# A change to a kernel

A Trainium2 kernel in raw Bass. Each change is traced through the code before it is run; then its result is given, and at the end why.

## The inputs

From the reference program:

~~~python
D_MODEL = 1024
BATCH = 1
SEQ = 512
DEPTH = 1
POOL_WIDTH = D_MODEL // 2
POOL_WINDOWS = (2, 4, 8, 16)
POOL_GROUPS = len(POOL_WINDOWS)
POOL_GROUP_DIM = POOL_WIDTH // POOL_GROUPS
SSM_WIDTH = D_MODEL // 2
SSM_GROUP_DIM = 16
SSM_GROUPS = SSM_WIDTH // SSM_GROUP_DIM
SSM_STATE = 64
N_BRANCHES = 2
IN_WIDTH = POOL_WIDTH + SSM_WIDTH + N_BRANCHES * D_MODEL
MEM_LEN = 256
X_HEADS = 4
X_HEAD_DIM = D_MODEL // X_HEADS
N_EXPERT_GROUPS = 4
EXPERTS_PER_GROUP = 4
N_EXPERTS = N_EXPERT_GROUPS * EXPERTS_PER_GROUP
TOP_K_IN_GROUP = 2
D_EXPERT = 512
RMS_EPS = 1e-6
DT_MIN = 1e-3
DT_MAX = 1e-1
kernel_name = "hybrid_pool_s5_xattn_hmoe"
~~~

The reference program's inputs, by name, type and shape:

~~~text
x: float32 [1, 512, 1024]
mem: float32 [1, 256, 1024]
norm_mix: float32 [1, 1024]
w_in: float32 [1, 1024, 3072]
pool_w: float32 [1, 4, 128, 128]
pool_scale: float32 [1, 512]
ssm_a_re: float32 [1, 32, 64]
ssm_a_im: float32 [1, 32, 64]
ssm_log_dt: float32 [1, 32]
ssm_b_re: float32 [1, 32, 64, 16]
ssm_b_im: float32 [1, 32, 64, 16]
ssm_c_re: float32 [1, 32, 16, 64]
ssm_c_im: float32 [1, 32, 16, 64]
ssm_d: float32 [1, 512]
glu_w: float32 [1, 512, 512]
glu_b: float32 [1, 512]
br_pool: float32 [1, 512, 1024]
br_ssm: float32 [1, 512, 1024]
w_out: float32 [1, 1024, 1024]
norm_x: float32 [1, 1024]
norm_mem: float32 [1, 1024]
x_wq: float32 [1, 1024, 1024]
x_wkv: float32 [1, 1024, 2048]
x_wo: float32 [1, 1024, 1024]
norm_ffn: float32 [1, 1024]
router_g_w: float32 [1, 1024, 4]
router_g_b: float32 [1, 4]
router_e_w: float32 [1, 1024, 4, 4]
router_e_b: float32 [1, 4, 4]
exp_w1: float32 [1, 16, 1024, 512]
exp_w3: float32 [1, 16, 1024, 512]
exp_w2: float32 [1, 16, 512, 1024]
norm_final: float32 [1024]
~~~

## The kernel

This version passes the check below. Parts that the changes do not touch are left out, as marked.

~~~python
import math
from contextlib import ExitStack
import concourse.bass as bass
from concourse import mybir
from concourse.alu_op_type import AluOpType as ALU
P = 128
SEQ, D, MEM = 512, 1024, 256
NT, KD, MT = SEQ // P, D // P, MEM // P
HALF = 512
POOL_G, SSM_G, SSM_C, SSM_N = 4, 32, 16, 64
LCH = 8
NCH = SEQ // LCH
SUP = 8
HEADS, HD = 4, 256
NE, F = 16, 512
CAP = 96
N_OVER = (2 * SEQ) // CAP
N_TILES = NE + N_OVER
SLOTS = N_TILES * CAP
RING = 6
RAW = 3
PADT = 16
EPS = 1e-6
BANKS = 8
def bass_hybrid_decoder_layer(nc: bass.Bass, x, mem, norm_mix, w_in, pool_w, pool_scale, ssm_a_re, ssm_a_im,
# ... lines 26 to 30 left out
    ACT, AX = mybir.ActivationFunctionType, mybir.AxisListType
    ctx = ExitStack()
    with ctx:
        places = {}
        def sb(name, shape, dt=f32):
            places[name] = -(-nc.sbuf_base // 32) * 32
            return ctx.enter_context(nc.sbuf_tensor(name, shape, dt))
        def sem(name):
            return ctx.enter_context(nc.semaphore(name))
# ... lines 40 to 48 left out
        before = sb("before", [P, P])
# ... lines 50 to 58 left out
        def rounded(name, shape):
            return nc.alloc_sbuf_tensor_at(name + "_r", shape, f32r, offset=places[name])
# ... lines 61 to 88 left out
        W = G_lo.rearrange("p (g x s j) -> p g x s j", g=SSM_G, x=2, s=SUP)
# ... lines 90 to 117 left out
        zp = areg[:, 2048:].rearrange("p (k t) -> p k t", k=POOL_G)
# ... lines 119 to 121 left out
        memT, mem_hi, mem_lo = (r.rearrange("p (k t) -> p k t", k=KD) for r in (memreg[:, :], ring_r[5][:, 0:2048], memreg_r[:, :]))
# ... lines 123 to 126 left out
        AR = areg
        def ar(at, n):
            return AR[:, at:at + n]
# ... lines 130 to 159 left out
        zsT = [greg[:, 2048 + 768 * a:2048 + 768 * a + KD * CAP].rearrange("p (k t) -> p k t", k=KD) for a in range(2)]
        silu = [greg[:, 3584 + 384 * a:3584 + 384 * a + 4 * CAP] for a in range(2)]
        hid = [greg[:, 4352 + 384 * a:4352 + 384 * a + 4 * CAP].rearrange("p (k t) -> p k t", k=4) for a in range(2)]
        hid_hi, hid_lo = ([greg_r[:, at_ + 384 * a:at_ + 384 * a + 4 * CAP].rearrange("p (k t) -> p k t", k=4) for a in range(2)]
                          for at_ in (7168, 4352))
        ysb = [greg[0:CAP, 5120 + D * a:5120 + D * (a + 1)] for a in range(2)]
        yg1, yg2 = ([r[:, 2048 * a + c * D:2048 * a + (c + 1) * D] for r in (kvreg, greg) for a in range(2)] for c in range(2))
        bank = [ctx.enter_context(nc.psum_tensor(f"bank{i}", [P, HALF], f32)) for i in range(BANKS)]
        kern_d = nc.dram_tensor("kern_d", [SSM_G, SSM_C, 15 * SSM_C], f32, kind="Internal").ap()
        z_d = nc.dram_tensor("z_d", [SEQ, D], f32, kind="Internal").ap()
        inv_d = nc.dram_tensor("inv_d", [SLOTS, 1], i32, kind="Internal").ap()
        y_d = nc.dram_tensor("y_d", [SLOTS, D], f32, kind="Internal").ap()
# ... lines 172 to 177 left out
        psum_filled, act_drained, dve_drained = sem("psum_filled"), sem("act_drained"), sem("dve_drained")
# ... lines 179 to 186 left out
        mem_rounded, mem_split = sem("mem_rounded"), sem("mem_split")
# ... lines 188 to 198 left out
        xg_used, zs_ready, up_done, gate_done = sem("xg_used"), sem("zs_ready"), sem("up_done"), sem("gate_done")
        w2_hi, w2_lo, hid_exact, hid_rounded = (sem(n) for n in ("w2_hi", "w2_lo", "hid_exact", "hid_rounded"))
        silu_ready, hid_ready, down_done = sem("silu_ready"), sem("hid_ready"), sem("down_done")
# ... lines 202 to 208 left out
        ORDER = []
        def jobs(name, n, engine):
            ORDER.extend((name, i, engine) for i in range(n))
# ... lines 212 to 234 left out
        ROWS = [((0, 1), None), ((2, 3), 0), ((4, 6), 1), ((5,), None), ((7,), 2), ((), 3)]
# ... lines 236 to 257 left out
        AT = {(n, i): k for k, (n, i, _) in enumerate(ORDER)}
# ... lines 259 to 262 left out
        def filled(name, i):
            return AT[name, i] + 1
        def drained(name, i):
            e, n = at[AT[name, i]]
            return (act_drained if e == "act" else dve_drained), n
        def bank_of(name, i):
            return bank[AT[name, i] % BANKS]
        wcol = lambda w, c: w[0, :, HALF * c:HALF * (c + 1)].rearrange("(k p) n -> p k n", p=P)
        FRONT = [("v", wcol(w_in, 1), ("v", 3)), ("z", wcol(w_in, 0), ("zp", 3)),
# ... lines 272 to 281 left out
        NF = len(FRONT)
        CH = {n: i for i, (n, _, _) in enumerate(FRONT)}
        front_loads = [16 * sum(1 for i in range(NF) if i % RAW == s and FRONT[i][0] != "toep") for s in range(RING)]
        def loaded(name):
            c = CH[name]
            if name == "toep":
                return toep_loaded, 16 * LCH
            return slot_loaded[c % RAW], 16 * sum(1 for i in range(c % RAW, c + 1, RAW) if FRONT[i][0] != "toep")
        def chunk(name, k, of=ring):
            return of[CH[name] % RAW][:, 0:(k * D if k == 4 and name != "glu" else k * HALF)].rearrange("p (k n) -> p k n", k=k)
        SPLIT = ["k0", "k1", "v0", "v1", "g0", "g1", "g2", "g3", "bp", "bs", "o0", "o1", "q0", "q1", "w0", "w1"]
        def hi_slot(name):
            return RAW + SPLIT.index(name) % 2
        def parts(name, k):
            return ring_r[hi_slot(name)][:, :].rearrange("p (k n) -> p k n", k=k), chunk(name, k, ring_r)
        def expert_slot(e, c):
            return 3 * e + c
        def expert_chunk(slot, k):
            return ring[slot][:, :].rearrange("p (k n) -> p k n", k=k)
# ... lines 301 to 304 left out
        def _(sp):
            for t in range(NT):
                sp.dma_start(h[:, t, :], x[0, P * t:P * (t + 1), :]).then_inc(x_loaded[t], 16)
            for c, (name, src, _) in enumerate(FRONT):
# ... lines 309 to 329 left out
                sp.dma_start(dst, src).then_inc(slot_loaded[c % RAW], 16)
            def load_expert(e, a, used, order=(0, 1, 2)):
                for c in order:
                    if used:
                        sp.wait_ge(*used[c])
                    s = expert_slot(a, c)
                    src = (w13[c] if c < 2 else w2v)[bass.ds(e, 1)].rearrange("e p k n -> p (e k) n")
                    sp.dma_start(expert_chunk(s, 8 if c < 2 else 4), src).then_inc(slot_loaded[s], 16)
            load_expert(0, 0, [(psum_filled, filled(*job)) for job in (("wo2", 6), ("wo2", 7), ("q", 7))], (2, 0, 1))
            load_expert(1, 1, [(psum_filled, filled("wo2", 7))] * 3)
            with sp.Fori(1, NE // 2) as i:
                for a in range(2):
                    load_expert(2 * i + a, a, [(up_done, 2 * i + a - 1), (gate_done, 2 * i + a - 1),
                                               (down_done, 4 * i + 2 * a - 2)])
            sp.wait_ge(tiles_ready, 1)
            n_over = sp.value_load(tile_i[0:1, N_OVER:N_OVER + 1], min_val=0, max_val=N_OVER)
            with sp.If(n_over > 0):
                with sp.Fori(0, n_over) as k:
                    ex = sp.value_load(tile_i[0:1, bass.ds(k, 1)], min_val=0, max_val=NE - 1)
                    sp.wait_ge(down_done, 2 * NE)
                    sp.wait_ge(o_down, k + 1)
                    for c in range(3):
                        src = (w13[c] if c < 2 else w2v)[bass.ds(ex, 1)].rearrange("e p k n -> p (e k) n")
                        sp.dma_start(expert_chunk(c, 8 if c < 2 else 4), src).then_inc(o_w, 16)
                sp.nop()
            with sp.Else():
# ... lines 356 to 362 left out
        def _(pool):
# ... lines 364 to 381 left out
            pool.dma_start(kern_d.rearrange("g c x -> (g c) x")[:, 0:7 * SSM_C].rearrange("(p r) x -> p r x", p=P),
                           zeros.rearrange("p (r x) -> p r x", r=4)).then_inc(zero_stored, 16)
            pool.dma_start(inv_d.rearrange("(p r) o -> p (r o)", p=CAP), zeros[0:CAP, 0:N_TILES].bitcast(i32)).then_inc(inv_zeroed, 16)
            for gi in range(POOL_G):
                w = 2 << gi
                for c in range(w - 1):
                    pool.memset(cntinv[:, gi, c:c + 1], 1.0 / (c + 1))
                ins = pool.memset(cntinv[:, gi, w - 1:], 1.0 / w)
            ins.then_inc(counts_ready, 1)
            for c in range(2):
                pool.wait_ge(mem_rounded, c + 1)
                pool.tensor_tensor(out=mem_lo[:, 4 * c:4 * c + 4, :], in0=memT[:, 4 * c:4 * c + 4, :], in1=mem_hi[:, 4 * c:4 * c + 4, :],
                                   op=ALU.subtract).then_inc(mem_split, 1)
            for name in ("k0", "k1", "v0", "v1"):
                for c in range(2):
                    half = slice(2048 * c, 2048 * (c + 1))
                    s_ = CH[name] % RAW
                    pool.wait_ge(weight_hi, 2 * SPLIT.index(name) + c + 1)
                    pool.tensor_tensor(out=ring_r[s_][:, half], in0=ring[s_][:, half], in1=ring_r[hi_slot(name)][:, half],
                                       op=ALU.subtract).then_inc(kv_lo, 1)
            pool.wait_ge(psum_filled, filled("mix", 3))
            pool.dma_start(rw[:, :, 0:4], router_g_w[0].rearrange("(k p) n -> p k n", p=P)).then_inc(router_loaded, 16)
            pool.dma_start(rw[:, :, 4:20], router_e_w[0].rearrange("(k p) g n -> p k (g n)", p=P)).then_inc(router_loaded, 16)
            pool.wait_ge(psum_filled, filled("bs", 7))
            pool.dma_start(h, x[0].rearrange("(t p) d -> p t d", p=P)).then_inc(h_loaded, 16)
            pool.wait_ge(ys_ready, 4)
            pool.dma_start(gain_ffn, norm_ffn.partition_broadcast(P).rearrange("p a d -> p (a d)")).then_inc(gains_loaded, 16)
            pool.dma_start(gain_fin, norm_final.partition_broadcast(P)).then_inc(gains_loaded, 16)
            pool.wait_ge(psum_filled, filled("q", 7))
            pool.dma_start(rb[:, 0:4], router_g_b.partition_broadcast(P).rearrange("p a n -> p (a n)")).then_inc(gains_loaded, 16)
# ... lines 412 to 427 left out
            def gather(e, a):
                pool.tensor_copy(idx_one[:, :], idx_first[:, bass.ds(e, 1)] if not isinstance(e, int) else idx_first[:, e:e + 1]).then_inc(idx_ready, 1)
                pool.wait_ge(idx_ready, e + 1)
                pool.sem_inc(pool_tick, 1)
                pool.indirect_dma_start(out=xg[a], out_offset=None, in_=z_d,
                                        in_offset=bass.IndirectOffsetOnAxis(ap=idx_one[:, :], axis=0)).then_inc(gathered[a], 16)
# ... lines 434 to 474 left out
        def _(act):
# ... lines 476 to 480 left out
            def link(ins):
                steps[0] += 1
                ins.then_inc(act_step, 1)
                act.wait_ge(act_step, steps[0])
# ... lines 485 to 492 left out
            for t in range(NT):
                act.wait_ge(x_rstd, t // 2 + 1)
                act.activation(h[:, t, :], h[:, t, :], ACT.Copy, scale=rs_x[:, t:t + 1]).then_inc(x_normed, 1)
            act.dma_start(cload[:, :, 0:64], ssm_c_re[0].rearrange("(t g) c n -> (g c) t n", t=4)).then_inc(ssmb_loaded, 16)
            act.dma_start(cload[:, :, 64:128], ssm_c_im[0].rearrange("(t g) c n -> (g c) t n", t=4)).then_inc(ssmb_loaded, 16)
# ... lines 498 to 504 left out
            def v_drained(lo, hi):
                for m in range(lo, hi):
                    act.wait_ge(psum_filled, filled("v", m))
                    act.activation(vT[:, m, :], bank_of("v", m)[:, :], ACT.Copy).then_inc(act_drained, 1)
            v_drained(0, 2)
            act.wait_ge(psum_filled, filled("cT", 0))
            b = bank_of("cT", 0)
            act.activation(Cy[0:64], b[0:64, :], ACT.Copy)
            act.activation(Cy[64:128], b[64:128, :], ACT.Copy, scale=-1.0)
            act.activation(Cw[0:64], b[64:128, :], ACT.Copy, scale=-1.0)
            act.activation(Cw[64:128], b[0:64, :], ACT.Copy, scale=-1.0).then_inc(act_drained, 1)
            v_drained(2, 4)
            act.wait_ge(mem_loaded, 16)
            for t in range(MT):
                act.activation(msq[:, t, :], mem_tok[:, t, :], ACT.Square, scale=1 / 32, accum_out=ss_m[:, t:t + 1]).then_inc(mem_squared, 1)
            act.wait_ge(mem_squared, MT)
            for m in range(4):
                act.wait_ge(psum_filled, filled("zp", m))
                act.activation(zp[:, m, PADT:], bank_of("zp", m)[:, :], ACT.Copy).then_inc(act_drained, 1)
            def round_weights(name):
                j = SPLIT.index(name)
                act.wait_ge(*loaded(name))
                if j >= 2:
                    act.wait_ge(psum_filled, filled(*FRONT[CH[SPLIT[j - 2]]][2]))
                for c in range(2):
                    half = slice(2048 * c, 2048 * (c + 1))
                    act.activation(ring_r[hi_slot(name)][:, half], ring[CH[name] % RAW][:, half], ACT.Copy).then_inc(weight_hi, 1)
            round_weights("k0")
            for c in range(2):
                act.wait_ge(*drained("memT", 2 + c))
                act.activation(mem_hi[:, 4 * c:4 * c + 4, :], memT[:, 4 * c:4 * c + 4, :], ACT.Copy).then_inc(mem_rounded, 1)
            for q in range(8):
                act.wait_ge(psum_filled, filled("bT", q))
                act.activation(bpow_m[:, 4 * q:4 * q + 4, :], bank_of("bT", q)[:, :].rearrange("p (g m) -> p g m", g=4),
                               ACT.Copy).then_inc(act_drained, 1)
            for q in range(8):
                act.wait_ge(psum_filled, filled("kern", q))
                act.activation(kern_sb[:, 4 * q:4 * q + 4, :], bank_of("kern", q)[0:SSM_C, :].rearrange("p (g m) -> p g m", g=4),
                               ACT.Copy).then_inc(act_drained, 1)
            act.wait_ge(*drained("kern", 7))
            act.dma_start(kern_d[:, :, 7 * SSM_C:].rearrange("g c x -> c g x"), kern_sb).then_inc(kern_stored, 16)
            round_weights("k1")
            act.wait_ge(pool_diff, POOL_G)
            for l in range(LCH):
                act.wait_ge(psum_filled, filled("vl", l))
                act.activation(vj[:, :, LCH - 1 - l, :], bank_of("vl", l)[0:NCH, :].rearrange("p (g c) -> p g c", g=SSM_G),
                               ACT.Copy).then_inc(act_drained, 1)
            act.wait_ge(kern_stored, 16)
            for q in range(4):
                act.wait_ge(psum_filled, filled("vch", q))
                act.activation(vch[:, 8 * q:8 * q + 8, :], bank_of("vch", q)[:, :].rearrange("p (g q) -> p g q", g=8),
                               ACT.Copy).then_inc(act_drained, 1)
            for q in range(4):
                act.wait_ge(psum_filled, filled("st", q))
# ... lines 559 to 561 left out
                act.activation(hin[0:64, gs, 1, :], b[64:128], ACT.Copy, scale=-1.0)
                act.activation(hin[64:128, gs, 1, :], b[0:64], ACT.Copy).then_inc(act_drained, 1)
            act.wait_ge(cols_loaded, 80)
            for g_ in range(4):
                act.wait_ge(psum_filled, filled("mix", g_))
                act.activation(ypT[:, g_, :], bank_of("mix", g_)[:, :], ACT.Copy, scale=pscale[:, g_:g_ + 1]).then_inc(act_drained, 1)
            for m in range(4):
                if m == 2:
                    round_weights("v0")
                act.wait_ge(psum_filled, filled("kk", m))
                act.activation(kT[:, 2 * m:2 * m + 2, :], bank_of("kk", m)[:, :].rearrange("p (k m) -> p k m", k=2),
                               ACT.Copy).then_inc(act_drained, 1)
            round_weights("v1")
            for n in range(4):
# ... lines 576 to 578 left out
                act.activation(vm[:, n % 2, HALF * (n // 2):HALF * (n // 2 + 1)], bank_of("vv", n)[:, :],
                               ACT.Copy).then_inc(act_drained, 1)
            for k in range(KD):
                act.activation(u_hi[:, k, :], uT[:, k, :], ACT.Copy).then_inc(u_rounded, 1)
            round_weights("g1")
            def gates(lo, hi):
                for m in range(lo, hi):
                    act.wait_ge(psum_filled, filled("gate", m))
                    act.activation(gT[:, m, :], bank_of("gate", m)[:, :], ACT.Sigmoid).then_inc(act_drained, 1)
            gates(0, 6)
            round_weights("g2")
            gates(6, 8)
            for m in range(4):
                act.wait_ge(*drained("yT", m))
                act.activation(ygT[:, m, :], vT[:, m, :], ACT.Gelu_apprx_tanh).then_inc(gelu_ready, 1)
            for m in range(4):
                act.activation(yp_hi[:, m, :], ypT[:, m, :], ACT.Copy).then_inc(yp_rounded, 1)
            for m in range(4):
                act.wait_ge(psum_filled, filled("glu", m))
                act.activation(vT[:, m, :], bank_of("glu", m)[:, :], ACT.Sigmoid, bias=glub[:, m:m + 1]).then_inc(act_drained, 1)
            for m in range(4):
                act.wait_ge(ys_ready, m + 1)
                act.activation(ys_hi[:, m, :], ysT[:, m, :], ACT.Copy).then_inc(ys_rounded, 1)
            gates(8, 10)
            round_weights("g3")
# ... lines 604 to 608 left out
            for m in range(KD):
                act.wait_ge(mg_exact, m + 1)
                act.activation(mg_hi[:, m, :], gT[:, m, :], ACT.Copy).then_inc(mg_rounded, 1)
            round_weights("o1")
            def round_hn(t):
                for n in range(2):
                    act.wait_ge(*drained("hT", 2 * t + n))
                    act.activation(hn_hi[:, 4 * n:4 * n + 4, P * t:P * (t + 1)], hnT[:, 4 * n:4 * n + 4, P * t:P * (t + 1)],
                                   ACT.Copy).then_inc(hn_rounded, 1)
            for t in range(NT):
                act.wait_ge(*drained("wo1", 2 * t + 1))
# ... lines 620 to 627 left out
            for m in range(8):
                act.wait_ge(psum_filled, filled("q", m))
                act.activation(qT[:, m, :], bank_of("q", m)[:, :], ACT.Copy).then_inc(act_drained, 1)
                if m == 5:
                    round_weights("w0")
            def probs(hd):
                for n in range(2):
                    act.wait_ge(neg_max, 2 * hd + n + 1)
                    if hd >= 2 and n == 0:
                        act.wait_ge(psum_filled, filled("pT", 2 * hd - 3))
                    b = bank_of("sc", 2 * hd + n)[:, :].rearrange("p (t m) -> p t m", t=2)
                    for s in range(2):
                        t = 2 * n + s
                        ins = act.activation(prob[:, hd % 2, t, :], b[:, s, :], ACT.Exp, scale=HD ** -0.5,
                                             bias=nmax[:, 4 * hd + t:4 * hd + t + 1], accum_out=esum[:, 4 * hd + t:4 * hd + t + 1])
                    ins.then_inc(act_drained, 1)
            def round_o(hd):
                for n in range(2):
                    act.wait_ge(*drained("pv", 2 * hd + n))
                    act.activation(o_hi[:, 2 * hd + n, :], oT[:, 2 * hd + n, :], ACT.Copy).then_inc(o_rounded, 1)
            for hd in range(HEADS + 1):
                if hd < HEADS:
                    probs(hd)
                if hd >= 1:
                    for n in range(2):
                        act.wait_ge(psum_filled, filled("pT", 2 * (hd - 1) + n))
                        act.activation(probT[:, (hd - 1) % 2, n, :], bank_of("pT", 2 * (hd - 1) + n)[:, :], ACT.Copy).then_inc(act_drained, 1)
                if hd == 0:
                    round_weights("w1")
# ... lines 657 to 659 left out
            def z_transposed(t):
                for n in range(2):
                    act.wait_ge(psum_filled, filled("zT", 2 * t + n))
                    act.activation(zT[:, 4 * n:4 * n + 4, P * t:P * (t + 1)],
                                   bank_of("zT", 2 * t + n)[:, :].rearrange("p (k t) -> p k t", k=4), ACT.Copy).then_inc(act_drained, 1)
            for t in range(NT):
                act.wait_ge(*drained("wo2", 2 * t + 1))
# ... lines 667 to 679 left out
            def expert(e, a, i, n_st):
                act.wait_ge(slot_loaded[expert_slot(a, 2)], front_loads[expert_slot(a, 2)] + 16 * i + 16)
                if not isinstance(e, int) or e > 0:
                    act.wait_ge(down_done, 2 * e)
                for c in range(2):
                    half = slice(2048 * c, 2048 * (c + 1))
                    act.activation(ureg_r[:, half], ring[expert_slot(a, 2)][:, half], ACT.Copy).then_inc(w2_hi, 1)
                act.wait_ge(up_done, e + 1)
                act.wait_ge(hid_ready, e + 1)
                act.activation(silu[a], bank[2 + 4 * a][:, 0:4 * CAP], ACT.Silu).then_inc(silu_ready, 1)
                act.wait_ge(down_done, 2 * e + 2)
                if n_st is not None:
                    act.wait_ge(y_stored[a], n_st)
                act.activation(ysb[a][:, HALF:D], bank[5][0:CAP, :], ACT.Copy).then_inc(y_act, 1)
                act.wait_ge(y_act, e + 2)
                act.wait_ge(y_dve, e + 2)
                act.dma_start(y_d[bass.ds(e * CAP, CAP), :], ysb[a]).then_inc(y_stored[a], 16)
# ... lines 697 to 705 left out
            with act.If(n_over > 0):
                act.wait_ge(rows_filled, 32)
                with act.Fori(0, n_over) as k:
                    act.wait_ge(o_up, k + 1)
                    act.activation(silu[0], bank[2][:, 0:4 * CAP], ACT.Silu).then_inc(o_silu, 1)
                    act.wait_ge(o_y, k + 1)
                    act.dma_start(y_d[bass.ds((k + NE) * CAP, CAP), :], ysb[0]).then_inc(o_stored, 16)
# ... lines 713 to 723 left out
        def _(dve):
            V = nc.vector
            steps = [0]
            def link(ins):
                steps[0] += 1
                ins.then_inc(dve_step, 1)
                dve.wait_ge(dve_step, steps[0])
            def tt(o_, a, b, op):
                return V.tensor_tensor(out=o_, in0=a, in1=b, op=op)
            def ts(o_, a, s1, op0, s2=None, op1=None):
                if op1 is None:
                    return V.tensor_scalar(o_, a, s1, None, op0)
                return V.tensor_scalar(o_, a, s1, s2, op0, op1)
# ... lines 737 to 754 left out
            def transposed(name, i, dst, gain):
                dve.wait_ge(psum_filled, filled(name, i))
                tt(dst, bank_of(name, i)[:, :].rearrange("p (k t) -> p k t", k=4), gain.unsqueeze(2).to_broadcast([P, 4, P]),
                   ALU.mult).then_inc(dve_drained, 1)
# ... lines 759 to 762 left out
            TWO_PI = 2 * math.pi
# ... lines 764 to 766 left out
            MAGIC = 1.5 * 2.0 ** 23
# ... lines 768 to 799 left out
            LR, LI, FR, FI = (lamL[:, n, :] for n in range(4))
            over_c = lambda a: a.unsqueeze(2).to_broadcast([P, SSM_G, SSM_C])
            dve.wait_ge(ssmb_loaded, 64)
            def swapped(dst, src):
                link(ts(dst[0:64], src[64:128], -1.0, ALU.mult))
                link(V.tensor_copy(dst[64:128], src[0:64]))
# ... lines 806 to 831 left out
            def scaled(dst, a, b, lo, n):
                four = [P, SSM_G, n, SSM_C]
                bc = lambda v: gc(v).unsqueeze(2).to_broadcast(four)
                pr, pi = (pw[:, lo:lo + n, x_, :].rearrange("p k g -> p g k").unsqueeze(3).to_broadcast(four) for x_ in range(2))
                tmp = gtmp_k[:, :, 0:n, :]
                link(tt(dst, bc(a), pr, ALU.mult))
                link(tt(tmp, bc(b), pi, ALU.mult))
                return tt(dst, dst, tmp, ALU.add)
# ... lines 840 to 869 left out
            def lo_of(lo, exact, hi):
                return tt(lo, exact, hi, ALU.subtract)
            def weights_lo(name):
                j = SPLIT.index(name)
                for c in range(2):
                    half = slice(2048 * c, 2048 * (c + 1))
                    s_ = CH[name] % RAW
                    dve.wait_ge(weight_hi, 2 * j + c + 1)
                    lo_of(ring_r[s_][:, half], ring[s_][:, half], ring_r[hi_slot(name)][:, half]).then_inc(weight_lo, 1)
# ... lines 879 to 881 left out
            S = stmp[:, 1024:1536].rearrange("p (g x s) -> p g x s", g=SSM_G, x=2)
# ... lines 883 to 960 left out
            def normed(t):
                dve.wait_ge(h_squared, t + 1)
                rstd(rs_h[:, t:t + 1], ss_h[:, t:t + 1])
                ts(xn[:, t, :], h[:, t, :], rs_h[:, t:t + 1], ALU.mult).then_inc(h_normed, 1)
            def h_transposed(t):
                for n in range(2):
                    transposed("hT", 2 * t + n, hnT[:, 4 * n:4 * n + 4, P * t:P * (t + 1)], gain_x[:, 4 * n:4 * n + 4])
            def residual(name, i):
                dve.wait_ge(psum_filled, filled(name, i))
                hs = h[:, i // 2, HALF * (i % 2):HALF * (i % 2 + 1)]
                tt(hs, hs, bank_of(name, i)[:, :], ALU.add).then_inc(dve_drained, 1)
            def hn_remainder(t):
                for n in range(2):
                    at_ = (slice(None), slice(4 * n, 4 * n + 4), slice(P * t, P * (t + 1)))
                    dve.wait_ge(hn_rounded, 2 * t + n + 1)
                    lo_of(hn_lo[at_], hnT[at_], hn_hi[at_]).then_inc(hn_split, 1)
# ... lines 977 to 991 left out
            def maxima(hd):
                for n in range(2):
                    dve.wait_ge(psum_filled, filled("sc", 2 * hd + n))
                    at_ = 4 * hd + 2 * n
                    link(V.tensor_reduce(out=rmax[:, at_:at_ + 2], in_=bank_of("sc", 2 * hd + n)[:, :].rearrange("p (t m) -> p t m", t=2),
                                         axis=AX.X, op=ALU.max))
                    ts(nmax[:, at_:at_ + 2], rmax[:, at_:at_ + 2], -HD ** -0.5, ALU.mult).then_inc(neg_max, 1)
            def divide(hd):
                for n in range(2):
                    dve.wait_ge(*drained("sc", 2 * hd + n))
                    at_ = 4 * hd + 2 * n
                    link(V.reciprocal(rsum[:, at_:at_ + 2], esum[:, at_:at_ + 2]))
                    for s in range(2):
                        t = 2 * n + s
                        ins = ts(prob[:, hd % 2, t, :], prob[:, hd % 2, t, :], rsum[:, at_ + s:at_ + s + 1], ALU.mult)
                    ins.then_inc(prob_ready, 1)
            maxima(0)
            def o_remainder(hd):
                for n in range(2):
                    dve.wait_ge(o_rounded, 2 * hd + n + 1)
                    lo_of(o_lo[:, 2 * hd + n, :], oT[:, 2 * hd + n, :], o_hi[:, 2 * hd + n, :]).then_inc(o_split, 1)
            for hd in range(HEADS + 1):
# ... lines 1014 to 1021 left out
                if hd >= 1:
                    for n in range(2):
                        dve.wait_ge(psum_filled, filled("pv", 2 * (hd - 1) + n))
                        V.tensor_copy(oT[:, 2 * (hd - 1) + n, :], bank_of("pv", 2 * (hd - 1) + n)[:, :]).then_inc(dve_drained, 1)
            o_remainder(HEADS - 2)
            o_remainder(HEADS - 1)
            dve.wait_ge(gains_loaded, 64)
            def logits_of(t):
                dve.wait_ge(psum_filled, filled("route", t))
                tt(logits[:, t, :], bank_of("route", t)[:, 0:20], rb, ALU.add).then_inc(dve_drained, 1)
            for t in range(NT):
                for n in range(2):
# ... lines 1034 to 1050 left out
            def first_max(mask, top, src, t_a, t_b):
                link(V.tensor_reduce(out=top, in_=src, axis=AX.X, op=ALU.max))
                link(tt(t_a, src, t4(top), ALU.is_equal))
                link(tt(t_a, t_a, n4(desc), ALU.mult))
                link(V.tensor_reduce(out=t_b, in_=t_a, axis=AX.X, op=ALU.max))
                link(tt(mask, t_a, t4(t_b), ALU.is_equal))
            gmask, esel, top1, top2, e2 = q4[2], q4[3], q4[4], q4[5], q4[6]
            first_max(gmask, r4[3], lg, q4[7], r4[4])
            tt(q4[1], lg, t4(r4[3]), ALU.subtract).then_inc(g_shift, 1)
            le4 = le.rearrange("p t (g e) -> p t g e", g=4)
            link(tt(e64[0].rearrange("p t (g e) -> p t g e", g=4), le4, gmask.unsqueeze(3).to_broadcast([P, NT, 4, 4]), ALU.mult))
# ... lines 1062 to 1067 left out
            first_max(top2, r4[6], e2, q4[7], r4[4])
            tt(r4[2], r4[6], r4[5], ALU.subtract).then_inc(e_shift, 1)
            for n, tm in ((1, top1), (2, top2)):
                link(tt(e64[n].rearrange("p t (g e) -> p t g e", g=4), gmask.unsqueeze(3).to_broadcast([P, NT, 4, 4]),
# ... lines 1072 to 1105 left out
            dve.wait_ge(psum_filled, filled("index", 0))
            V.tensor_copy(idx_first[:, :], bank_of("index", 0)[0:CAP, 0:NE]).then_inc(dve_drained, 1)
            dve.wait_ge(*drained("index", 0))
            dve.sem_inc(first_ready, 1)
# ... lines 1110 to 1136 left out
            def rows_transposed(e, a):
                dve.wait_ge(xg_used, e + 1)
                V.tensor_copy(zsT[a][:, 0:4, :], bank[0][:, 0:4 * CAP].rearrange("p (k t) -> p k t", k=4))
                V.tensor_copy(zsT[a][:, 4:8, :], bank[1][:, 0:4 * CAP].rearrange("p (k t) -> p k t", k=4)).then_inc(zs_ready, 1)
            def expert(e, a):
                for c in range(2):
                    half = slice(2048 * c, 2048 * (c + 1))
                    s_ = expert_slot(a, 2)
                    dve.wait_ge(w2_hi, 2 * e + c + 1)
                    lo_of(ring_r[s_][:, half], ring[s_][:, half], ureg_r[:, half]).then_inc(w2_lo, 1)
                dve.wait_ge(silu_ready, e + 3)
                dve.wait_ge(gate_done, e + 1)
                tt(hid[a].rearrange("p k t -> p (k t)"), silu[a], bank[3 + 4 * a][:, 0:4 * CAP], ALU.mult).then_inc(hid_exact, 1)
                dve.wait_ge(hid_exact, e + 1)
                V.tensor_copy(hid_hi[a], hid[a]).then_inc(hid_rounded, 1)
                dve.wait_ge(hid_rounded, e + 1)
                lo_of(hid_lo[a], hid[a], hid_hi[a]).then_inc(hid_ready, 1)
            def left(e, a, n_st):
                dve.wait_ge(down_done, 2 * e + 1)
                if n_st is not None:
                    dve.wait_ge(y_stored[a], n_st)
                V.tensor_copy(ysb[a][:, 0:HALF], bank[4][0:CAP, :]).then_inc(y_dve, 1)
            rows_transposed(0, 0)
            expert(0, 0)
            rows_transposed(1, 1)
            left(0, 0, None)
# ... lines 1163 to 1177 left out
            with dve.If(n_over > 0):
                with dve.Fori(0, n_over) as k:
                    dve.wait_ge(o_xT, k + 1)
                    V.tensor_copy(zsT[0][:, 0:4, :], bank[0][:, 0:4 * CAP].rearrange("p (k t) -> p k t", k=4))
                    V.tensor_copy(zsT[0][:, 4:8, :], bank[1][:, 0:4 * CAP].rearrange("p (k t) -> p k t", k=4)).then_inc(o_zs, 1)
                    dve.wait_ge(o_silu, k + 1)
                    dve.wait_ge(o_gate, k + 1)
                    tt(hid[0].rearrange("p k t -> p (k t)"), silu[0], bank[3][:, 0:4 * CAP], ALU.mult).then_inc(o_hid, 1)
                    dve.wait_ge(o_down, k + 2)
                    dve.wait_ge(y_stored[0], 8 * NE)
                    V.tensor_copy(ysb[0][:, 0:HALF], bank[4][0:CAP, :])
                    V.tensor_copy(ysb[0][:, HALF:D], bank[5][0:CAP, :]).then_inc(o_y, 1)
                dve.nop()
            with dve.Else():
# ... lines 1192 to 1203 left out
        def _(pe):
            def claim(name, i):
                n = AT[name, i]
                assert ORDER[n][:2] == (name, i) and n == claimed[0]
                claimed[0] += 1
                if n >= BANKS:
                    pe.wait_ge(*drained(*ORDER[n - BANKS][:2]))
                return bank[n % BANKS]
            claimed = [0]
            def mm(o_, l_, r_, first, last):
                return nc.tensor.matmul(o_, lhsT=l_, rhs=r_, start=first, stop=last)
            def tr(o_, i_, p=P):
                return nc.tensor.transpose(o_, i_, ident[0:p, 0:p])
            def rows_to_columns(name, src, t):
                for n in range(2):
                    b = claim(name, 2 * t + n)
                    for k in range(4):
                        ins = tr(b[:, P * k:P * (k + 1)], src[:, t, P * (4 * n + k):P * (4 * n + k + 1)])
                    ins.then_inc(psum_filled, 1)
            def project(name, i, w, m, act_in, nk=KD):
                b = claim(name, i)
                for k in range(nk):
                    ins = mm(b[:, :], w[:, k, P * m:P * (m + 1)], act_in[:, k, :], k == 0, k == nk - 1)
                ins.then_inc(psum_filled, 1)
            def three(o_, l_, r_, at_l, at_r, first, last):
                mm(o_, l_[0][at_l], r_[0][at_r], first, False)
                mm(o_, l_[0][at_l], r_[1][at_r], False, False)
                return mm(o_, l_[1][at_l], r_[0][at_r], False, last)
            def project_split(name, i, w, m, act_in, nk=KD):
                b = claim(name, i)
                for k in range(nk):
                    ins = three(b[:, :], w, act_in, (slice(None), k, slice(P * m, P * (m + 1))), (slice(None), k), k == 0, k == nk - 1)
                ins.then_inc(psum_filled, 1)
            def weights_split(name):
                j = SPLIT.index(name)
                if j < 4:
                    pe.wait_ge(kv_lo, 2 * j + 2)
                else:
                    pe.wait_ge(weight_lo, 2 * j - 6)
# ... lines 1243 to 1328 left out
            for q in range(8):
# ... lines 1330 to 1334 left out
                ins.then_inc(psum_filled, 1)
            def gates(lo, hi):
                for m in range(lo, hi):
                    if m % 4 == 0:
                        weights_split(f"g{m // 4}")
                    project_split("gate", m, parts(f"g{m // 4}", 8), m % 4, (u_hi, u_lo))
# ... lines 1341 to 1363 left out
            def by_rows(name, i, src, w):
                t, n = i // 2, i % 2
                if t == 0:
                    weights_split(w[n])
                b = claim(name, i)
                for k in range(KD):
                    ins = three(b[:, :], src, parts(w[n], 8), (slice(None), k, slice(P * t, P * (t + 1))), (slice(None), k), k == 0, k == KD - 1)
                ins.then_inc(psum_filled, 1)
# ... lines 1372 to 1409 left out
            def route(t):
                b = claim("route", t)
                pe.wait_ge(*drained("zT", 2 * t + 1))
                for k in range(KD):
                    ins = mm(b[:, 0:20], zT[:, k, P * t:P * (t + 1)], rw[:, k, :], k == 0, k == KD - 1)
                ins.then_inc(psum_filled, 1)
# ... lines 1416 to 1431 left out
            mm(b[:, 0:64], ones[:, :], m_cum[:, 0:64], False, True)
            mm(b[:, 64:80], ones[:, :], m_cum[:, 64:80], True, True).then_inc(psum_filled, 1)
            pe.wait_ge(at_rank_ready, 1)
            b = claim("index", 0)
# ... lines 1436 to 1438 left out
            ins.then_inc(psum_filled, 1)
            pe.wait_ge(*drained("rank", 0))
            pe.wait_ge(*drained("index", 0))
            def transposes(e, a, n_g):
                pe.wait_ge(gathered[a], n_g)
                pe.wait_ge(zs_ready, e + 1)
                for k in range(KD):
                    ins = tr(bank[k // 4][:, CAP * (k % 4):CAP * (k % 4 + 1)], xg[a][:, P * k:P * (k + 1)], CAP)
                ins.then_inc(xg_used, 1)
            def up(a, s, b_, n_w, done):
                pe.wait_ge(slot_loaded[s], n_w)
                w = expert_chunk(s, 8)
                for m in range(4):
                    for k in range(KD):
                        ins = mm(b_[:, CAP * m:CAP * (m + 1)], w[:, k, P * m:P * (m + 1)], zsT[a][:, k, :], k == 0, k == KD - 1)
                ins.then_inc(done, 1)
            def expert(e, a, i, n_next):
                s0, s1, s2 = (expert_slot(a, c) for c in range(3))
                pe.wait_ge(zs_ready, e + 2)
                pe.wait_ge(silu_ready, e + 1)
                up(a, s0, bank[2 + 4 * a], front_loads[s0] + 16 * i + 16, up_done)
                pe.wait_ge(hid_ready, e + 1)
                up(a, s1, bank[3 + 4 * a], front_loads[s1] + 16 * i + 16, gate_done)
                if n_next is not None:
                    transposes(e + 1, 1 - a, n_next)
                pe.wait_ge(w2_lo, 2 * e + 2)
                pe.wait_ge(hid_ready, e + 3)
                w = [r.rearrange("p (k n) -> p k n", k=4) for r in (ureg_r[:, :], ring_r[s2][:, :])]
                for n, drained_by in ((0, y_dve), (1, y_act)):
                    pe.wait_ge(drained_by, e + 1)
                    for k in range(4):
                        ins = three(bank[4 + n][0:CAP, :], (hid_hi[a], hid_lo[a]), w, (slice(None), k),
                                    (slice(None), k, slice(HALF * n, HALF * (n + 1))), k == 0, k == 3)
                    ins.then_inc(down_done, 1)
# ... lines 1473 to 1484 left out
            with pe.If(n_over > 0):
                with pe.Fori(0, n_over) as k:
# ... lines 1487 to 1492 left out
                    for c, done in ((0, o_up), (1, o_gate)):
                        w = expert_chunk(c, 8)
                        for m in range(4):
                            for kk in range(KD):
                                ins = mm(bank[2 + c][:, CAP * m:CAP * (m + 1)], w[:, kk, P * m:P * (m + 1)], zsT[0][:, kk, :], kk == 0, kk == KD - 1)
                        ins.then_inc(done, 1)
                    pe.wait_ge(o_hid, k + 1)
                    w = expert_chunk(2, 4)
# ... lines 1501 to 1508 left out
_INS = ['x', 'mem', 'norm_mix', 'w_in', 'pool_w', 'pool_scale', 'ssm_a_re', 'ssm_a_im', 'ssm_log_dt', 'ssm_b_re', 'ssm_b_im', 'ssm_c_re', 'ssm_c_im', 'ssm_d', 'glu_w', 'glu_b', 'br_pool', 'br_ssm', 'w_out', 'norm_x', 'norm_mem', 'x_wq', 'x_wkv', 'x_wo', 'norm_ffn', 'router_g_w', 'router_g_b', 'router_e_w', 'router_e_b', 'exp_w1', 'exp_w3', 'exp_w2', 'norm_final']
_OUTS = [((1, SEQ, D), 'float32')]
def kernel(**inputs):
# ... lines 1512 to 1517 left out
    for name in _INS:
        a = _np.ascontiguousarray(inputs[name])
        arrays[f"in_{name}_dram"] = a
        args.append(nc.dram_tensor(f"in_{name}_dram", a.shape, _mybir.dt.from_np(a.dtype), kind="ExternalInput").ap())
    for i, (shape, dtype) in enumerate(_OUTS):
        dt = _mybir.dt.from_np(_np.dtype(dtype))
        args.append(nc.dram_tensor(f"out_{i}_dram", shape, dt, kind="ExternalOutput").ap())
# ... lines 1525 to 1528 left out
~~~

## The check

Each version is built for the chip and then run in the instruction-level simulator with its race detector on. The run must end, and the outputs must be finite and agree with the reference within bounds. A version can fail by a data race, a semaphore race, a deadlock, NaN or inf, wrong values, a read of memory that it has not written, or a refusal by the build. The simulator fills memory that was never written with NaN and refuses most reads of bytes that still belong to an earlier tile. The race detector takes semaphore waits and drains, with what follows from them, as order. Queue order serves between TensorE's matmuls and transposes, except in the row-tile case below; on another engine it does not order a compute instruction's write after an earlier compute instruction's read, whatever the distance. It also counts as data races, when nothing orders them, two engines on one PSUM bank and 32-partition quadrant, reads included; two matmuls from different row tiles of one tiling mode into one bank and quadrant; and two Pool instructions in which different Q7 cores both read or both write the same 16 partitions, the cores being counted from each operand's start partition. A wait on an engine's compute instruction covers its earlier compute instructions. Most reads of SBUF or PSUM bytes last written under another tensor's name are refused, padding included.

## Change 1, to the kernel above

~~~diff
--- before.py
+++ after.py
@@ -339,7 +339,7 @@
             load_expert(1, 1, [(psum_filled, filled("wo2", 7))] * 3)
             with sp.Fori(1, NE // 2) as i:
                 for a in range(2):
-                    load_expert(2 * i + a, a, [(up_done, 2 * i + a - 1), (gate_done, 2 * i + a - 1),
+                    load_expert(2 * i + a, a, [(up_done, 2 * i + a - 1), (gate_done, 4 * i + 2 * a - 2),
                                                (down_done, 4 * i + 2 * a - 2)])
             sp.wait_ge(tiles_ready, 1)
             n_over = sp.value_load(tile_i[0:1, N_OVER:N_OVER + 1], min_val=0, max_val=N_OVER)
@@ -388,17 +388,21 @@
                     pool.memset(cntinv[:, gi, c:c + 1], 1.0 / (c + 1))
                 ins = pool.memset(cntinv[:, gi, w - 1:], 1.0 / w)
             ins.then_inc(counts_ready, 1)
-            for c in range(2):
-                pool.wait_ge(mem_rounded, c + 1)
-                pool.tensor_tensor(out=mem_lo[:, 4 * c:4 * c + 4, :], in0=memT[:, 4 * c:4 * c + 4, :], in1=mem_hi[:, 4 * c:4 * c + 4, :],
-                                   op=ALU.subtract).then_inc(mem_split, 1)
-            for name in ("k0", "k1", "v0", "v1"):
+            def kv_weights_lo(name):
                 for c in range(2):
                     half = slice(2048 * c, 2048 * (c + 1))
                     s_ = CH[name] % RAW
                     pool.wait_ge(weight_hi, 2 * SPLIT.index(name) + c + 1)
                     pool.tensor_tensor(out=ring_r[s_][:, half], in0=ring[s_][:, half], in1=ring_r[hi_slot(name)][:, half],
                                        op=ALU.subtract).then_inc(kv_lo, 1)
+            kv_weights_lo("k0")
+            kv_weights_lo("k1")
+            for c in range(2):
+                pool.wait_ge(mem_rounded, c + 1)
+                pool.tensor_tensor(out=mem_lo[:, 4 * c:4 * c + 4, :], in0=memT[:, 4 * c:4 * c + 4, :], in1=mem_hi[:, 4 * c:4 * c + 4, :],
+                                   op=ALU.subtract).then_inc(mem_split, 1)
+            kv_weights_lo("v0")
+            kv_weights_lo("v1")
             pool.wait_ge(psum_filled, filled("mix", 3))
             pool.dma_start(rw[:, :, 0:4], router_g_w[0].rearrange("(k p) n -> p k n", p=P)).then_inc(router_loaded, 16)
             pool.dma_start(rw[:, :, 4:20], router_e_w[0].rearrange("(k p) g n -> p k (g n)", p=P)).then_inc(router_loaded, 16)
@@ -518,9 +522,6 @@
             for t in range(MT):
                 act.activation(msq[:, t, :], mem_tok[:, t, :], ACT.Square, scale=1 / 32, accum_out=ss_m[:, t:t + 1]).then_inc(mem_squared, 1)
             act.wait_ge(mem_squared, MT)
-            for m in range(4):
-                act.wait_ge(psum_filled, filled("zp", m))
-                act.activation(zp[:, m, PADT:], bank_of("zp", m)[:, :], ACT.Copy).then_inc(act_drained, 1)
             def round_weights(name):
                 j = SPLIT.index(name)
                 act.wait_ge(*loaded(name))
@@ -530,6 +531,11 @@
                     half = slice(2048 * c, 2048 * (c + 1))
                     act.activation(ring_r[hi_slot(name)][:, half], ring[CH[name] % RAW][:, half], ACT.Copy).then_inc(weight_hi, 1)
             round_weights("k0")
+            for m in range(4):
+                if m == 2:
+                    round_weights("k1")
+                act.wait_ge(psum_filled, filled("zp", m))
+                act.activation(zp[:, m, PADT:], bank_of("zp", m)[:, :], ACT.Copy).then_inc(act_drained, 1)
             for c in range(2):
                 act.wait_ge(*drained("memT", 2 + c))
                 act.activation(mem_hi[:, 4 * c:4 * c + 4, :], memT[:, 4 * c:4 * c + 4, :], ACT.Copy).then_inc(mem_rounded, 1)
@@ -543,7 +549,6 @@
                                ACT.Copy).then_inc(act_drained, 1)
             act.wait_ge(*drained("kern", 7))
             act.dma_start(kern_d[:, :, 7 * SSM_C:].rearrange("g c x -> c g x"), kern_sb).then_inc(kern_stored, 16)
-            round_weights("k1")
             act.wait_ge(pool_diff, POOL_G)
             for l in range(LCH):
                 act.wait_ge(psum_filled, filled("vl", l))
@@ -585,12 +590,13 @@
                 for m in range(lo, hi):
                     act.wait_ge(psum_filled, filled("gate", m))
                     act.activation(gT[:, m, :], bank_of("gate", m)[:, :], ACT.Sigmoid).then_inc(act_drained, 1)
-            gates(0, 6)
-            round_weights("g2")
-            gates(6, 8)
+            gates(0, 5)
             for m in range(4):
                 act.wait_ge(*drained("yT", m))
                 act.activation(ygT[:, m, :], vT[:, m, :], ACT.Gelu_apprx_tanh).then_inc(gelu_ready, 1)
+            gates(5, 6)
+            round_weights("g2")
+            gates(6, 8)
             for m in range(4):
                 act.activation(yp_hi[:, m, :], ypT[:, m, :], ACT.Copy).then_inc(yp_rounded, 1)
             for m in range(4):
@@ -1145,12 +1151,16 @@
                     dve.wait_ge(w2_hi, 2 * e + c + 1)
                     lo_of(ring_r[s_][:, half], ring[s_][:, half], ureg_r[:, half]).then_inc(w2_lo, 1)
                 dve.wait_ge(silu_ready, e + 3)
-                dve.wait_ge(gate_done, e + 1)
-                tt(hid[a].rearrange("p k t -> p (k t)"), silu[a], bank[3 + 4 * a][:, 0:4 * CAP], ALU.mult).then_inc(hid_exact, 1)
-                dve.wait_ge(hid_exact, e + 1)
-                V.tensor_copy(hid_hi[a], hid[a]).then_inc(hid_rounded, 1)
-                dve.wait_ge(hid_rounded, e + 1)
-                lo_of(hid_lo[a], hid[a], hid_hi[a]).then_inc(hid_ready, 1)
+                for c, (k0, k1) in enumerate(((0, 3), (3, 4))):
+                    dve.wait_ge(gate_done, 2 * e + c + 1)
+                    part = slice(k0 * CAP, k1 * CAP)
+                    b = bank[3 + 4 * a][:, part] if c == 0 else bank[2 + 4 * a][:, 4 * CAP:5 * CAP]
+                    tt(hid[a][:, k0:k1, :].rearrange("p k t -> p (k t)"), silu[a][:, part], b, ALU.mult).then_inc(hid_exact, 1)
+                    dve.wait_ge(hid_exact, 2 * e + c + 1)
+                    V.tensor_copy(hid_hi[a][:, k0:k1, :], hid[a][:, k0:k1, :]).then_inc(hid_rounded, 1)
+                    dve.wait_ge(hid_rounded, 2 * e + c + 1)
+                    ins = lo_of(hid_lo[a][:, k0:k1, :], hid[a][:, k0:k1, :], hid_hi[a][:, k0:k1, :])
+                ins.then_inc(hid_ready, 1)
             def left(e, a, n_st):
                 dve.wait_ge(down_done, 2 * e + 1)
                 if n_st is not None:
@@ -1445,20 +1455,22 @@
                 for k in range(KD):
                     ins = tr(bank[k // 4][:, CAP * (k % 4):CAP * (k % 4 + 1)], xg[a][:, P * k:P * (k + 1)], CAP)
                 ins.then_inc(xg_used, 1)
-            def up(a, s, b_, n_w, done):
+            def up(a, s, b_, n_w, ms, done):
                 pe.wait_ge(slot_loaded[s], n_w)
                 w = expert_chunk(s, 8)
-                for m in range(4):
+                for n, m in enumerate(ms):
                     for k in range(KD):
-                        ins = mm(b_[:, CAP * m:CAP * (m + 1)], w[:, k, P * m:P * (m + 1)], zsT[a][:, k, :], k == 0, k == KD - 1)
+                        ins = mm(b_[:, CAP * n:CAP * (n + 1)], w[:, k, P * m:P * (m + 1)], zsT[a][:, k, :], k == 0, k == KD - 1)
                 ins.then_inc(done, 1)
             def expert(e, a, i, n_next):
                 s0, s1, s2 = (expert_slot(a, c) for c in range(3))
                 pe.wait_ge(zs_ready, e + 2)
                 pe.wait_ge(silu_ready, e + 1)
-                up(a, s0, bank[2 + 4 * a], front_loads[s0] + 16 * i + 16, up_done)
+                up(a, s0, bank[2 + 4 * a], front_loads[s0] + 16 * i + 16, range(4), up_done)
                 pe.wait_ge(hid_ready, e + 1)
-                up(a, s1, bank[3 + 4 * a], front_loads[s1] + 16 * i + 16, gate_done)
+                up(a, s1, bank[3 + 4 * a], front_loads[s1] + 16 * i + 16, range(3), gate_done)
+                pe.wait_ge(silu_ready, e + 3)
+                up(a, s1, bank[2 + 4 * a][:, 4 * CAP:5 * CAP], front_loads[s1] + 16 * i + 16, (3,), gate_done)
                 if n_next is not None:
                     transposes(e + 1, 1 - a, n_next)
                 pe.wait_ge(w2_lo, 2 * e + 2)
~~~

### Trace

1. The hunks in order.
- H1, SP: the reload of slot `expert_slot(a, 1)` waits `gate_done >= 4i+2a-2`.
- H2, Pool: order becomes k0 lo, k1 lo, the `mem_lo` loop, v0, v1; `weight_hi`, `kv_lo`, `mem_rounded`, `mem_split`.
- H3 to H5, ACT: `round_weights("k0")` moves before the `zp` drains, `round_weights("k1")` moves between zp 1 and zp 2; `ring_r[3]`, `ring_r[4]`, `loaded`.
- H6, ACT: the Gelu block moves between gate 4 and gate 5; `ygT`, `vT`, `gelu_ready`.
- H7, DVE: `expert` runs in two parts; `gate_done`, `hid_exact`, `hid_rounded` count twice per expert; part 1 reads `bank[2+4a][:, 384:480]`.
- H8, PE: the gate projection splits into m = 0..2 in `bank[3+4a]` and m = 3 in `bank[2+4a][:, 384:480]`, behind a new wait `silu_ready >= e+3`.

2. H1. After expert e, `gate_done` is 2e+2. Loading expert 2i+a overwrites the slot of expert 2i+a-2, which needs 2(2i+a-2)+2 = 4i+2a-2. With i=1, a=0: 2. With i=4, a=1: expert 9 needs expert 7, 16. With i=7, a=1: 28, expert 13 done. All match, and the second increment sits on the last matmul that reads the slot.

3. Preloaded values. DVE waits `silu_ready >= e+3` for the Silu of expert e, so the semaphore starts at 2. PE's `silu_ready >= e+1` therefore means the Silu of expert e-2. `hid_ready >= e+3` before the down projection gives the same offset of 2, so `hid_ready >= e+1` means DVE finished expert e-2. The preloading lines are left out; the offsets follow from the printed waits.

4. H8, PE against ACT on `bank[2+4a]`. ACT's Silu reads columns 0:384. The new write to 384:480 stands behind `pe.wait_ge(silu_ready, e + 3)`, so that read is complete. Silu(e) needs `up_done >= e+1`, given before, `hid_ready >= e+1`, and `down_done >= 2e` for the w2 copies, given by PE in expert e-1. No cycle arises. 480 columns fit a bank of 512; the slice `b_[:, 0:96]` of a 96-wide view is in range. `start=True` clears written bits only, and the groups run one after another.

5. H7, DVE against PE within one expert. Part 0 reads `bank[3+4a][:, 0:288]` after `gate_done >= 2e+1` while PE writes `bank[2+4a]`: different banks. Part 1 reads `bank[2+4a]` after `gate_done >= 2e+2`. Shapes agree: `hid[:, 0:3]` is 288 wide, `hid[:, 3:4]` and `silu[:, 288:384]` are 96 wide. The chain waits 2e+c+1 match one increment per part. `hid_ready` on the last subtract covers the earlier one. Each `tt` has one PSUM input.

6. H7 against the next user of `bank[2+4a]`. DVE is now a reader of this bank. The next writer is the up projection of expert e+2. In PE's `expert` the order is:
`pe.wait_ge(zs_ready, e + 2)`, `pe.wait_ge(silu_ready, e + 1)`, `up(a, s0, bank[2 + 4 * a], ...)`, then `pe.wait_ge(hid_ready, e + 1)`.
The wait on `hid_ready >= e+1` comes after that write, which raises the question whether the write is ordered after DVE's read of expert e-2. An earlier wait covers it: PE's expert e-2 executes `pe.wait_ge(hid_ready, e' + 3)` with e' = e-2 before its down projection, and that increment follows DVE's part 1 read of the bank. For e=2: expert 0 waited `hid_ready >= 3`. For e=15: expert 13 waited 16. The write after read is ordered.

7. Silu(e+2) reading the bank after DVE(e): ordered through `up_done`, and also by `act.wait_ge(hid_ready, e + 1)`. Overflow loop: PE writes `bank[2]` after its expert 14 waited `hid_ready >= 17`, which covers DVE's read. The overflow path uses `o_gate`, not `gate_done`.

8. Deadlock in the expert loop. PE now stalls for Silu(e) before `transposes(e + 1, ...)`. ACT expert(e-1) ends by waiting on `down_done >= 2e`, `y_stored`, `y_act`, `y_dve`. `left(e-1)` on DVE needs `down_done >= 2e-1` and, by the printed order, follows `rows_transposed(e)`, whose transposes PE issued in expert e-1. None of these needs transposes(e+1). The DVE loop body is left out; the printed prologue order `expert(0,0)`, `rows_transposed(1,1)`, `left(0,0)` is consistent with PE.

9. H2. `weight_hi` counts: k0 gives 1, 2 and k1 gives 3, 4; the order k0, k1, v0 on ACT is unchanged. Pool now waits `weight_hi >= 4` before `mem_lo`; ACT gives it before `mem_rounded` and needs nothing from `mem_split` for it. All these Pool instructions span 128 partitions from partition 0, so each core keeps its own 16 partitions. `hi_slot` is 3 for k0 and 4 for k1; `mem_hi` is `ring_r[5][:, 0:2048]`, so they are disjoint.

10. H3 to H5, deadlock question. `round_weights("k0")` waits `loaded("k0")` before zp 0 is drained. FRONT begins v (slot 0, freed by ("v", 3)), z (slot 1, freed by ("zp", 3)); the third element is used as `filled(*...)`. If k1 sits in slot 1, its load waits `filled("zp", 3)`, and ACT waits for it having drained zp 0 and 1. PE's `claim` of zp 3 needs the drain of the job eight places earlier, which precedes zp 0 in ORDER; ACT's `act_drained` counting follows ORDER, so ACT has passed it if it is an ACT job. A slot freed by a job eight or more places after the first undrained `zp` would close a cycle. FRONT lines 272 to 281 and ORDER are left out, so this is not decided on printed lines.

11. H3 to H5, earlier write of `ring_r[3]` and `ring_r[4]`. For j < 2 there is no `psum_filled` wait, so these writes are ordered only by ACT's earlier waits. The k0 rounding loses the four `filled("zp", m)` waits ahead of it; k1 loses the zp 2 and zp 3, memT, bT and kern waits. If ring slots 3 or 4 hold early scratch, a race or a name mismatch would follow. The aliasing lines 61 to 126 are partly left out; the printed ones name only `ring_r[5]`, `areg`, `memreg`, `greg`. The operands themselves are unchanged.

12. H6. Gelu does not increment `act_drained`, so drain counts keep their order. Gelu waits `drained("yT", m)` with gates 0..4 drained, where before gates 0..7 were. PE must fill yT 3 without gate 5 drained and without `weight_hi` for g2. Gates 8 and up need g2 and are drained by ACT after the glu jobs, which follow the Gelu; yT may still be interleaved with them in ORDER. `ROWS` pairs gates (0,1), (2,3), (4,6), (5), (7) with row numbers 0..3 in some interleaving whose use is left out. yT 3 at position n needs the drain of n-8; that reaches gate 5 only if eight jobs lie between them. The `ygT` write loses the waits on `filled("gate", 5..7)` and `loaded("g2")`; whether `ygT` aliases something read by those is not printed.

13. Weighing. The printed expert path closes on every count. The riskiest new access is DVE's read of `bank[2+4a][:, 384:480]` against the next up projection, closed by `pe.wait_ge(hid_ready, e + 3)`; the PE write beside the Silu read is closed by `pe.wait_ge(silu_ready, e + 3)`. Steps 10 to 12 leave a possible deadlock or race on omitted lines, none shown by the printed ones. The forecast is a pass.

Verdict before the run: it passes the check (chance of passing: 66 in 100).

### Result

The version passed the check.

## Why change 1 passed

A near version failed with a data race:

~~~text
PsumBankConflict: PSUM bank conflict (core 0): DVE READ(bank3) and the earlier PE WRITE(bank3) both use PSUM bank 3, partitions 0-31, and nothing orders them: the earlier instruction is PE instruction #2127 and engine DVE is only synchronized with PE instructions through #2119.
Prior Instruction I-5042 :  PE Matmult out=[dt.float32@bank3_set+288:[[512, 128], [1, 96]]] in=[dt.float32@greg_set+2720:[[8192, 128], [1, 96]], dt.float32@slot1_set+3968:[[4096, 128], [1, 128]]] start_tensor_calc=False stop_tensor_calc=True tile_size=(128, 128) tile_position=(0, 0)  update:S[gate_done]++1
[cut]
~~~

From that version to this one:

~~~diff
--- before.py
+++ after.py
@@ -1155,5 +1155,6 @@
                     dve.wait_ge(gate_done, 2 * e + c + 1)
                     part = slice(k0 * CAP, k1 * CAP)
-                    tt(hid[a][:, k0:k1, :].rearrange("p k t -> p (k t)"), silu[a][:, part], bank[3 + 4 * a][:, part], ALU.mult).then_inc(hid_exact, 1)
+                    b = bank[3 + 4 * a][:, part] if c == 0 else bank[2 + 4 * a][:, 4 * CAP:5 * CAP]
+                    tt(hid[a][:, k0:k1, :].rearrange("p k t -> p (k t)"), silu[a][:, part], b, ALU.mult).then_inc(hid_exact, 1)
                     dve.wait_ge(hid_exact, 2 * e + c + 1)
                     V.tensor_copy(hid_hi[a][:, k0:k1, :], hid[a][:, k0:k1, :]).then_inc(hid_rounded, 1)
@@ -1455,19 +1456,20 @@
                     ins = tr(bank[k // 4][:, CAP * (k % 4):CAP * (k % 4 + 1)], xg[a][:, P * k:P * (k + 1)], CAP)
                 ins.then_inc(xg_used, 1)
-            def up(a, s, b_, n_w, done, parts_):
+            def up(a, s, b_, n_w, ms, done):
                 pe.wait_ge(slot_loaded[s], n_w)
                 w = expert_chunk(s, 8)
-                for m in range(4):
+                for n, m in enumerate(ms):
                     for k in range(KD):
-                        ins = mm(b_[:, CAP * m:CAP * (m + 1)], w[:, k, P * m:P * (m + 1)], zsT[a][:, k, :], k == 0, k == KD - 1)
-                    if m + 1 in parts_:
-                        ins.then_inc(done, 1)
+                        ins = mm(b_[:, CAP * n:CAP * (n + 1)], w[:, k, P * m:P * (m + 1)], zsT[a][:, k, :], k == 0, k == KD - 1)
+                ins.then_inc(done, 1)
             def expert(e, a, i, n_next):
                 s0, s1, s2 = (expert_slot(a, c) for c in range(3))
                 pe.wait_ge(zs_ready, e + 2)
                 pe.wait_ge(silu_ready, e + 1)
-                up(a, s0, bank[2 + 4 * a], front_loads[s0] + 16 * i + 16, up_done, (4,))
+                up(a, s0, bank[2 + 4 * a], front_loads[s0] + 16 * i + 16, range(4), up_done)
                 pe.wait_ge(hid_ready, e + 1)
-                up(a, s1, bank[3 + 4 * a], front_loads[s1] + 16 * i + 16, gate_done, (3, 4))
+                up(a, s1, bank[3 + 4 * a], front_loads[s1] + 16 * i + 16, range(3), gate_done)
+                pe.wait_ge(silu_ready, e + 3)
+                up(a, s1, bank[2 + 4 * a][:, 4 * CAP:5 * CAP], front_loads[s1] + 16 * i + 16, (3,), gate_done)
                 if n_next is not None:
                     transposes(e + 1, 1 - a, n_next)
~~~

The weakest place is the split of the gate projection. DVE starts part 0 after `gate_done >= 2e+1`, while PE still runs the eight matmuls of m = 3. The rule is in the check and in the Trainium skill, "PSUM — Partial Sum Buffer": two engines may not use one bank and quadrant unordered, even on disjoint columns.

The near version kept m = 3 in `bank[3 + 4 * a]`. Its message names the last matmul of that group: `bank3_set+288`, 96 wide, `slot1_set+3968` = 7·512 + 384, `greg_set+2720` = 2048 + 7·96. DVE was synchronized through #2119 and the write is #2127, eight (`KD`) later, so the reader is the part 0 `tt` on columns 0:288; part 1 waits on `gate_done >= 2e+2`, which that write gives.

This version sends m = 3 to `bank[2 + 4 * a][:, 4 * CAP:5 * CAP]`, so part 0 has its bank alone. That spare range shares a bank with the Silu read, and `pe.wait_ge(silu_ready, e + 3)` orders the write after it (removal not run). DVE reads it after `gate_done >= 2e+2`. The next up projection into that bank follows `pe.wait_ge(hid_ready, e + 3)`. The pass comes from the simulator; a chip was not run.

The trace in hindsight. Steps 4 to 6 decided it; step 5's "different banks" is what the near version lacked. Their counts hold.

Step 11 is false in "name only `ring_r[5]`, `areg`, `memreg`, `greg`": that range also prints `G_lo` and `memreg_r`, and `greg` appears later. Step 12 is false in "only if eight jobs lie between them": the claim waits on n − 8, so seven between them are enough. Its "`ROWS` pairs gates" is false too: the jobs in `ROWS` are `wo1` jobs.

Steps 3, 8, 9, 10, 11 and 12 rested on left-out lines. The pass settles their deadlock and aliasing doubts for the simulator.

To carry over. When a consumer is made to start on part of a matmul result while TensorE finishes the rest, check that the rest goes to another PSUM bank, since disjoint columns of one bank and quadrant still conflict. Then check that the borrowed bank's other readers and its next writer are ordered by waits.
